# A change to a kernel

A Trainium2 kernel in raw Bass. Each change is traced through the code before it is run; then its result is given, and at the end why.

## The inputs

From the reference program:

~~~python
D_MODEL = 1024
BATCH = 1
SEQ = 512
DEPTH = 1
DEC_BATCH = 1
DEC_SEQ = 1024
PAST_LEN = 128
GRID_W = 64
N_Q_HEADS = 8
N_KV_HEADS = 2
GQA_GROUP = N_Q_HEADS // N_KV_HEADS
HEAD_DIM = 64
ATTN_WIDTH = N_Q_HEADS * HEAD_DIM
KV_WIDTH = N_KV_HEADS * HEAD_DIM
ROPE_THETA = 10000.0
Q_BLOCK = 128
M_HEADS = 4
M_HEAD_DIM = 128
M_WIDTH = M_HEADS * M_HEAD_DIM
M_CHUNK = 64
N_GATE_PRE = 4 * M_HEADS
D_FF = 2816
CONV_W = 3
EPS = 1e-6
IN_SIZES = (ATTN_WIDTH, KV_WIDTH, KV_WIDTH,
            M_WIDTH, M_WIDTH, M_WIDTH, M_WIDTH,
            N_GATE_PRE,
            D_MODEL, D_MODEL)
D_IN = ATTN_WIDTH + 2 * KV_WIDTH + 4 * M_WIDTH + N_GATE_PRE + 2 * D_MODEL
kernel_name = "hybrid_axial_gqa_mlstm_convffn_encoder"
_drawn_inputs = setup_inputs
def setup_inputs(seed: int = 0) -> dict:
    key = jax.random.key(seed)
    ks = jax.random.split(key, 24)
    f32 = jnp.float32
    def w(k, shape, fan_in):
        return jax.random.normal(k, shape, f32) * (fan_in ** -0.5)
    def gain(k, shape):
        return 1.0 + 0.05 * jax.random.normal(k, shape, f32)
    kb = jax.random.split(ks[17], 4)
    fbias = jnp.linspace(3.0, 6.0, M_HEADS, dtype=f32)
    b_if = jnp.concatenate([
        0.1 * jax.random.normal(kb[0], (M_HEADS,), f32),
        fbias + 0.1 * jax.random.normal(kb[1], (M_HEADS,), f32),
        0.1 * jax.random.normal(kb[2], (M_HEADS,), f32),
        fbias + 0.1 * jax.random.normal(kb[3], (M_HEADS,), f32)])
    b_if = jnp.tile(b_if[None], (DEPTH, 1))
    return {
        "x_prompt": jax.random.normal(ks[0], (BATCH, SEQ, D_MODEL), f32),
        "x_sample": jax.random.normal(ks[1], (DEC_BATCH, DEC_SEQ, D_MODEL), f32),
        "norm_mix_pre": gain(ks[2], (DEPTH, D_MODEL)),
        "w_in": w(ks[3], (DEPTH, D_MODEL, D_IN), D_MODEL),
        "b_if": b_if,
        "q_norm": gain(ks[4], (DEPTH, HEAD_DIM)),
        "k_norm": gain(ks[5], (DEPTH, HEAD_DIM)),
        "mlstm_norm": gain(ks[6], (DEPTH, M_WIDTH)),
        "w_attn_o": w(ks[7], (DEPTH, ATTN_WIDTH, D_MODEL), ATTN_WIDTH),
        "w_mlstm_o": w(ks[8], (DEPTH, M_WIDTH, D_MODEL), M_WIDTH),
        "w_out": w(ks[9], (DEPTH, D_MODEL, D_MODEL), D_MODEL),
        "norm_mix_post": gain(ks[10], (DEPTH, D_MODEL)),
        "norm_ffn_pre": gain(ks[11], (DEPTH, D_MODEL)),
        "w_up": w(ks[12], (DEPTH, D_MODEL, 2 * D_FF), D_MODEL),
        "conv_w": w(ks[13], (DEPTH, CONV_W, D_FF), CONV_W),
        "conv_b": 0.01 * jax.random.normal(ks[14], (DEPTH, D_FF), f32),
        "w_down": w(ks[15], (DEPTH, D_FF, D_MODEL), D_FF),
        "norm_ffn_post": gain(ks[16], (DEPTH, D_MODEL)),
    }
def setup_inputs(seed=0):
    import zlib
    import numpy as np
    out = dict(_drawn_inputs(seed))
    spreads = {}
    factors = {'q_norm': 8.0, 'k_norm': 8.0, 'conv_b': 8.0, 'mlstm_norm': 2.683}
    for name, (base, spread) in spreads.items():
        noise = np.random.default_rng([zlib.crc32(name.encode()), seed]).standard_normal(out[name].shape)
        drawn = base * np.exp(spread * noise) if base else spread * noise
        out[name] = __import__('jax').numpy.asarray(drawn.astype(out[name].dtype))
    for name, factor in factors.items():
        out[name] = (out[name] * factor).astype(out[name].dtype)
    return out
~~~

## The kernel

This version passes the check below. Parts that the changes do not touch are left out, as marked.

~~~python
from contextlib import ExitStack
import concourse.bass as bass
from concourse import mybir
F32 = mybir.dt.float32
F32R = mybir.dt.float32r
ACT = mybir.ActivationFunctionType
ALU = mybir.AluOpType
AX_X = mybir.AxisListType.X
P = 128
D = 1024
KD = D // P
SEG_TILES = (4, 8)
NT = sum(SEG_TILES)
TOK = NT * P
CH = 512
NCH = TOK // CH
GRID_W = 64
HEAD = 64
NQ, NKV = 8, 2
# ... lines 20 to 22 left out
MH, MD = 4, 128
# ... lines 24 to 45 left out
def norm_and_qkv(nc, k):
    with ExitStack() as ctx:
        def sb(name, shape, dt=F32):
            return ctx.enter_context(nc.sbuf_tensor(name, shape, dt))
        used = []
        def sem(name):
            used.append(ctx.enter_context(nc.semaphore(name)))
            return used[-1]
# ... lines 54 to 145 left out
        def _(act):
# ... lines 147 to 156 left out
            def keep_hi(t):
                act.wait_ge(x_turned, t + 1)
                if t >= 2:
                    act.wait_ge(qkv_done, t - 1)
                    act.wait_ge(h_out[t % 2], 32 * (t // 2))
                act.activation(h_hi[t % 2][:, :, :], pT[:, :, :], ACT.Copy).then_inc(h_hi_done, 1)
            def qk_stats(t):
# ... lines 164 to 171 left out
                act.activation(v_hi[:, b, :], pQ[:, b, QK:QKV], ACT.Copy).then_inc(v_copied, 1)
# ... lines 173 to 176 left out
                act.activation(g_pad[:, b, :].rearrange("p (a d n) -> p d a n", a=2, d=2)[:, :, :, 0:MH],
                               pQ[:, b, QKV:WQ].rearrange("p (d a n) -> p d a n", d=2, a=2),
                               ACT.Copy).then_inc(gates_placed, 1)
# ... lines 180 to 182 left out
            def keep_qkT(t):
# ... lines 184 to 186 left out
                act.activation(qkT_hi[:, t % 2, :, :], pR[:, 0:QK // P, :], ACT.Copy).then_inc(qkT_copied, 1)
                act.activation(k.gates[:, cols(t)], pR[:, QK // P, :], ACT.Copy).then_inc(gates_kept, 1)
# ... lines 189 to 196 left out
            keep_hi(0)
            keep_hi(1)
            statistics(2)
            for t in range(NT):
                if t + 2 < NT:
                    keep_hi(t + 2)
# ... lines 203 to 209 left out
        def _(dve):
            def split_w(kt):
# ... lines 212 to 214 left out
                dve.tensor_tensor(wq_lo[:, kt, :], raw[:, kt % 4, :], wq_hi[:, kt, :].bitcast(F32),
                                  ALU.subtract).then_inc(w_split, 1)
            def scale(t):
                b = t % 2
                dve.wait_ge(rooted, t + 1)
                dve.reciprocal(stat[:, 4 + b:5 + b], stat[:, 2 + b:3 + b]).then_inc(rs_ready, 1)
# ... lines 221 to 223 left out
                dve.scalar_tensor_tensor(out=xs[:, b, :], in0=x_t[:, b, :], scalar=stat[:, 4 + b:5 + b],
                                         in1=gain[:, :], op0=ALU.mult, op1=ALU.mult).then_inc(x_scaled, 1)
            def keep_lo(t):
                dve.wait_ge(h_hi_done, t + 1)
                dve.tensor_tensor(h_lo[t % 2][:, :, :], pT[:, :, :], h_hi[t % 2][:, :, :].bitcast(F32),
                                  ALU.subtract).then_inc(h_lo_done, 1)
            def qk_norm(t):
                b = t % 2
                dve.wait_ge(qk_squared, t + 1)
                dve.tensor_reduce(qstat[:, 0, :], qk_sq[:, :, :], AX_X, ALU.add).then_inc(qk_summed, 1)
                dve.wait_ge(v_copied, t + 1)
                dve.wait_ge(gates_placed, t + 1)
                dve.tensor_tensor(v_lo[:, b, :], pQ[:, b, QK:QKV], v_hi[:, b, :].bitcast(F32),
                                  ALU.subtract).then_inc(v_split, 1)
                dve.wait_ge(qk_rooted, t + 1)
                dve.reciprocal(qstat[:, 2, :], qstat[:, 1, :]).then_inc(qk_rs, 1)
# ... lines 240 to 242 left out
                dve.tensor_tensor(qk_n[:, :, :], pQ[:, b, 0:QK].rearrange("p (h d) -> p h d", d=HEAD),
                                  qstat[:, 2, :].unsqueeze(2).to_broadcast([P, NHEADS_QK, HEAD]),
                                  ALU.mult).then_inc(qk_normed, 1)
                dve.wait_ge(qk_normed, t + 1)
                dve.tensor_tensor(qk_n[:, :, :], qk_n[:, :, :], qk_gain[:, :, :], ALU.mult).then_inc(qk_gained, 1)
            def keep_qk_lo(t):
                dve.wait_ge(qkT_copied, t + 1)
                dve.wait_ge(gates_kept, t + 1)
                dve.tensor_tensor(qkT_lo[:, t % 2, :, :], pR[:, 0:QK // P, :], qkT_hi[:, t % 2, :, :].bitcast(F32),
                                  ALU.subtract).then_inc(qkT_split, 1)
# ... lines 253 to 266 left out
            dve.tensor_scalar(qk_gain[:, 0:NQ, :], qk_gain[:, 0:NQ, :], Q_SCALE, None, ALU.mult).then_inc(gain_scaled, 1)
# ... lines 268 to 278 left out
        def _(pool):
            pool.wait_ge(const_in, 16 * (NHEADS_QK + 2))
            for t in range(NT):
# ... lines 282 to 284 left out
                c_row, s_row = (a[:, t:t + 1, :].to_broadcast([P, NHEADS_QK, HEAD // 2]) for a in (cos, sin))
# ... lines 286 to 288 left out
                pool.tensor_tensor(rot_a[:, :, :], x0, c_row, ALU.mult).then_inc(half_a, 1)
                pool.tensor_tensor(rot_b[:, :, :], x1, s_row, ALU.mult).then_inc(half_a, 1)
# ... lines 291 to 293 left out
                pool.tensor_tensor(turned[:, :, :, 0], rot_a[:, :, :], rot_b[:, :, :],
                                   ALU.subtract).then_inc(qk_rot, 1)
                pool.wait_ge(qk_rot, 2 * t + 1)
                pool.tensor_tensor(rot_a[:, :, :], x0, s_row, ALU.mult).then_inc(half_a, 1)
                pool.tensor_tensor(rot_b[:, :, :], x1, c_row, ALU.mult).then_inc(rot_free, 1)
                pool.wait_ge(half_a, 3 * t + 3)
                pool.wait_ge(rot_free, t + 1)
                pool.tensor_tensor(turned[:, :, :, 1], rot_a[:, :, :], rot_b[:, :, :],
                                   ALU.add).then_inc(qk_rot, 1)
        @block.tensor
        def _(pe):
            def turn_x(t):
# ... lines 306 to 308 left out
                for kt in range(KD):
                    last = pe.transpose(pT[:, kt, :], xs[:, t % 2, kt * P:(kt + 1) * P], k.ident[:, :])
# ... lines 311 to 325 left out
            def turn_qk(t):
# ... lines 327 to 331 left out
                for a in range(QK // P):
                    pe.transpose(pR[:, a, :], qk_r[:, 2 * a:2 * a + 2, :].rearrange("p h d -> p (h d)"),
                                 k.ident[:, :])
                pe.transpose(pR[:, QK // P, :], g_pad[:, t % 2, :], k.ident[:, :]).then_inc(qk_turned, 1)
# ... lines 336 to 349 left out
class Projection:
    RAW, OUT = 2, 4
    def __init__(self, nc, ctx, sem, k, tag, tiles, slots):
        def sb(name, shape, dt=F32):
            return ctx.enter_context(nc.sbuf_tensor(name + tag, shape, dt))
# ... lines 355 to 361 left out
        self.pZ = ctx.enter_context(nc.psum_tensor("pZ" + tag, [P, 2, CH], F32))
# ... lines 363 to 373 left out
        c, kt = divmod(j - self.slots, KD)
# ... lines 375 to 383 left out
        c, kt = divmod(j, KD)
# ... lines 385 to 402 left out
    def high(self, act, g):
# ... lines 404 to 406 left out
        act.activation(self.w_hi[:, g % 2], self.raw[:, g % 2], ACT.Copy).then_inc(self.hi_done, 1)
    def low(self, dve, g):
        dve.wait_ge(self.hi_done, g + 1)
        dve.tensor_tensor(self.w_lo[:, g % 2], self.raw[:, g % 2], self.w_hi[:, g % 2].bitcast(F32),
                          ALU.subtract).then_inc(self.split, 1)
    def keep(self, act, g):
# ... lines 413 to 415 left out
        act.activation(self.z_st[:, g % self.OUT, :], self.pZ[:, g % 2, :], ACT.Copy).then_inc(self.kept, 1)
    def unit(self, pe, x):
        g, kt = divmod(x, KD)
# ... lines 419 to 431 left out
        elif i == len(self.tiles) - 1:
            done.then_inc(self.h_free, 1)
def attention(nc, k):
    with ExitStack() as ctx:
        def sb(name, shape, dt=F32):
            return ctx.enter_context(nc.sbuf_tensor(name, shape, dt))
        used = []
        def sem(name):
            used.append(ctx.enter_context(nc.semaphore(name)))
            return used[-1]
        H2 = HEAD
        fill = Projection(nc, ctx, sem, k, "_a", list(range(4 * MH)), 12)
        UNITS = [(g, c, NQ // NKV * g + j) for g in range(NKV) for c in range(NCH) for j in range(NQ // NKV)]
        KT = [SEG_OF_CHUNK[c][1] - SEG_OF_CHUNK[c][0] for _, c, _ in UNITS]
        STEPS = [(u, s) for u in range(len(UNITS)) for s in range(KT[u] // 2)]
        NU, NS = len(UNITS), len(STEPS)
        FIRST = [STEPS.index((u, 0)) for u in range(NU)] + [NS]
        LEAD = 4
        PIECES = [[] for _ in range(NS + LEAD)]
        BEGUN = [0]
        for u in range(NU):
            at = range(FIRST[u - 1] - 3, FIRST[u] - 3) if u else range(-LEAD, -LEAD + 1)
            n = 4 * KT[u] // 4
            for i, slot in enumerate(at):
                PIECES[slot + LEAD] += [(u, p) for p in range(n * i // len(at), n * (i + 1) // len(at))]
            BEGUN.append(BEGUN[-1] + n)
        DUE = units_by_slot(fill.units, NS + LEAD)
        ENDS = fill.ends(DUE)
# ... lines 460 to 479 stand in the diff
        fixed, fixed_v, bias_in, bias_zero = sem("att_fixed"), sem("att_fixed_v"), sem("bias_in"), sem("bias_zero")
        pieced, reduced, topped = sem("pieced"), sem("reduced"), sem("topped")
        m_turned, m_kept = sem("m_turned"), sem("m_kept")
# ... lines 483 to 490 stand in the diff
        block = ctx.enter_context(nc.Block())
        def keys(u, step):
            first = SEG_OF_CHUNK[UNITS[u][1]][0] + 2 * step
            return first, first + 1
        def slots():
            return range(-LEAD, NS)
        def ending(i):
            return [u for u in range(NU) if FIRST[u + 1] == i + 1]
        def starting(i):
            return [u for u in range(NU) if FIRST[u] == i]
        def ended_before(i):
# ... lines 502 to 515 stand in the diff
            def load_k(g, s):
                cols = slice(0, CH) if s == 0 else slice(CH, TOK)
                rows = slice((NQ + g) * H2, (NQ + g + 1) * H2)
                for dst, src in ((k_st[0:H2, cols], k.qk_hi), (k_st[H2:P, cols], k.qk_hi), (k_m[0:H2, cols], k.qk_lo)):
                    sp.dma_start(dst.bitcast(F32), src[rows, cols]).then_inc(kv_in[s], 16)
            def load_v(g, s):
                t = slice(0, SEG_TILES[0]) if s == 0 else slice(SEG_TILES[0], NT)
                for half, src in ((0, k.v_hi), (1, k.v_lo)):
                    sp.dma_start(v_both[:, t, half * H2:(half + 1) * H2].bitcast(F32),
                                 src.rearrange("(t p) d -> p t d", p=P)[:, t, g * H2:(g + 1) * H2]).then_inc(v_in[s], 16)
            def store_a(u):
                g, c, h = UNITS[u]
                sp.wait_ge(normed, u + 1)
                sp.dma_start(k.aT[h * H2:(h + 1) * H2, c * CH:(c + 1) * CH], o_out[:, u % 2, :]).then_inc(a_out[u % 2], 16)
# ... lines 530 to 546 left out
            fill.load_w(sp, 2)
            fill.load_w(sp, 3)
            asked = fill.slots
            seg1, half_way = FIRST[NQ // NKV], FIRST[NU // 2]
            for i in slots():
                for u in starting(i + 2):
# ... lines 553 to 569 stand in the diff
                        fill.load_w(sp, g + 4)
                    fill.store(sp, g)
# ... lines 572 to 579 stand in the diff
                fill.store(sp, g)
            store_a(NU - 1)
            fill.wait_stores(sp)
            for b in range(2):
                sp.wait_ge(a_out[b], 16 * (NU // 2))
            sp.wait_ge(scans_out, 32)
        @block.gpsimd
        def _(pool):
            pool.memset(k_m[H2:H2 + 1, :].bitcast(F32), -1.0).then_inc(fixed, 1)
            pool.wait_ge(fixed, 1)
# ... lines 590 to 596 stand in the diff
                    pool.tensor_copy(acc[:, u % 2, :], probs[:, i % 2, :]).then_inc(added_up, 1)
                else:
                    pool.wait_ge(added_up, i)
                    pool.tensor_tensor(acc[:, u % 2, :], acc[:, u % 2, :], probs[:, i % 2, :], ALU.add).then_inc(added_up, 1)
# ... lines 601 to 620 stand in the diff
                    act.wait_ge(o_added, u)
                act.activation(o_half[:, :], pO[H2:P, :], ACT.Copy).then_inc(halved, 1)
            def gate_parts(n):
                if n == 0:
                    act.wait_ge(bias_in, 64)
                    act.activation(gi[:, :], k.gates[0:R, :], ACT.Identity, bias=bias_i[:, 0:1]).then_inc(g_act, 1)
                elif n == 1:
                    act.activation(gf[:, :], k.gates[R:2 * R, :], ACT.Identity, bias=bias_f[:, 0:1]).then_inc(g_act, 1)
                elif n == 2:
                    act.wait_ge(g_act, 2)
                    act.activation(t0[:, :], gf[:, :], ACT.Abs).then_inc(g_act, 1)
                elif n == 3:
                    act.wait_ge(g_act, 3)
                    act.activation(t1[:, :], t0[:, :], ACT.Exp, scale=-1.0).then_inc(g_act, 1)
                elif n == 4:
                    act.wait_ge(g_act, 4)
                    act.activation(t0[:, :], t1[:, :], ACT.Ln, bias=k.one[0:R, 0:1]).then_inc(g_act, 1)
            for g in range(2):
                fill.high(act, g)
            for i in slots():
                if i + 1 >= 0 and i + 1 < NS:
                    exp(i + 1)
                for u in starting(i + 3):
                    keep_top(u)
                if i + 1 >= 0 and i + 1 < NS:
                    keep_hi(i + 1)
                for g in ended_before(i):
                    fill.keep(act, g)
                    if g + 2 < fill.groups:
                        fill.high(act, g + 2)
                for u in ending(i):
                    halve(u)
                gate_parts(i - 4)
            for g in ended_before(NS):
                fill.keep(act, g)
            act.wait_ge(g_turned, 2)
# ... lines 657 to 663 stand in the diff
        def _(dve):
            def reduce(u, p):
                n = KT[u] // 4
                qb, s = p // n, p % n
                at = BEGUN[u] + p
                dve.wait_ge(pieced, at + 1)
                if n == 1:
                    if u and p == 0:
                        dve.wait_ge(m_turned, u)
                    dve.tensor_reduce(tops[:, qb, H2:H2 + 1], pM[:, :], AX_X, ALU.max).then_inc(reduced, 1)
                else:
                    dve.tensor_reduce(top2[:, qb, s:s + 1], pM[:, :], AX_X, ALU.max).then_inc(reduced, 1)
            def top(u):
                dve.wait_ge(reduced, BEGUN[u + 1])
                if KT[u] == 4:
                    dve.sem_inc(topped, 1)
                else:
                    if u:
                        dve.wait_ge(m_turned, u)
                    dve.tensor_tensor(tops[:, :, H2:H2 + 1], top2[:, :, 0:1], top2[:, :, 1:2], ALU.max).then_inc(topped, 1)
            def keep_lo(i):
                dve.wait_ge(hi_done, i + 1)
                dve.tensor_tensor(p_lo[:, i % 3, :], probs[:, i % 2, :], p_hi[:, i % 3, :].bitcast(F32),
                                  ALU.subtract).then_inc(lo_done, 1)
            def fold(u):
                dve.wait_ge(added_up, FIRST[u + 1])
                dve.tensor_tensor(s_f[:, :], acc[:, u % 2, 0:CH], acc[:, u % 2, CH:2 * CH], ALU.add).then_inc(folded, 1)
                dve.wait_ge(folded, u + 1)
                if u:
                    dve.wait_ge(summed, u)
                dve.tensor_copy(s_hi[:, :], s_f[:, :]).then_inc(fold_hi, 1)
                dve.wait_ge(fold_hi, u + 1)
                dve.tensor_tensor(s_lo[:, :], s_f[:, :], s_hi[:, :].bitcast(F32), ALU.subtract).then_inc(fold_split, 1)
            def add_halves(u):
                dve.wait_ge(halved, u + 1)
                if u:
                    dve.wait_ge(normed, u)
# ... lines 701 to 761 stand in the diff
                for g in ended_before(i):
                    if g + 2 < fill.groups:
                        fill.low(dve, g + 2)
                for u, p in PIECES[i + LEAD]:
                    reduce(u, p)
                for u in starting(i + 4):
# ... lines 768 to 782 stand in the diff
        def _(pe):
            done = [0]
            def project(n):
                for x in range(done[0], done[0] + n):
                    fill.unit(pe, x)
                done[0] += n
            def piece(u, p):
                g, c, h = UNITS[u]
                n = KT[u] // 4
                qb, s = p // n, p % n
# ... lines 793 to 795 left out
                    pe.wait_ge(kv_in[0 if c == 0 else 1], 48 * (g + 1))
                if at:
                    pe.wait_ge(reduced, at)
                k0 = SEG_OF_CHUNK[c][0] * P + s * CH
                pe.matmul(pM[:, :], q_st[:, u % 3, qb * P:(qb + 1) * P], k_st[:, k0:k0 + CH],
                          start=True, stop=True).then_inc(pieced, 1)
# ... lines 802 to 821 stand in the diff
                pe.wait_ge(lo_done, i + 1)
                if step == 0:
                    pe.wait_ge(v_in[0 if c == 0 else 1], 32 * (g + 1))
                    if u:
                        pe.wait_ge(o_added, u)
                for a, kt in enumerate(keys(u, step)):
                    cols = slice(a * CH, (a + 1) * CH)
                    pe.matmul(pO[:, :], v_both[:, kt, :], p_hi[:, i % 3, cols], start=step == 0 and a == 0, stop=False)
                    last = pe.matmul(pO[:, :], v_both[:, kt, :], p_lo[:, i % 3, cols], start=False,
                                     stop=2 * step + a == KT[u] - 1)
# ... lines 832 to 866 stand in the diff
                    weigh(i)
# ... lines 868 to 896 stand in the diff
        def sb(name, shape, dt=F32):
            return ctx.enter_context(nc.sbuf_tensor(name, shape, dt))
        used = []
        def sem(name):
            used.append(ctx.enter_context(nc.semaphore(name)))
            return used[-1]
# ... lines 903 to 905 left out
        negA = sb("negA_rows", [P, 2, TOK])
        negA_m = sb("negA_masked", [P, MRING, P])
        q_hi, q_lo = sb("mq_hi", [P, TOK], F32R), sb("mq_lo", [P, TOK], F32R)
        k_hi, k_lo = sb("mk_hi", [P, TOK], F32R), sb("mk_lo", [P, TOK], F32R)
        v_hi, v_lo = sb("mv_hi", [P, NT, MD], F32R), sb("mv_lo", [P, NT, MD], F32R)
        ones = sb("m_ones", [P, 2], F32R)
# ... lines 912 to 914 left out
        s_hi, s_lo = sb("w_sum_hi", [P, 2, CH], F32R), sb("w_sum_lo", [P, 2, CH], F32R)
# ... lines 916 to 919 left out
        pS = ctx.enter_context(nc.psum_tensor("pMS", [P, 2, CH], F32))
        pN = ctx.enter_context(nc.psum_tensor("pMN", [P, 2, CH], F32))
        pV = ctx.enter_context(nc.psum_tensor("pMV", [P, 2, 4, MD], F32))
# ... lines 923 to 926 left out
        scored, decayed, multiplied = sem("m_scored"), sem("decayed"), sem("multiplied")
# ... lines 928 to 933 left out
        STEPS = [(c, i) for c in range(NCH) for i in range(*SEG_OF_CHUNK[c])]
        ONE = []
# ... lines 936 to 941 left out
        NS, NI = len(STEPS), len(ONE)
        LAST = [max(m for m, x in enumerate(ONE) if STEPS[x[0]][0] == c) for c in range(NCH)]
        ITEMS = [(n, m) for n in range(MH) for m in range(NI)]
        FIRST = [n * NI + min(m for m, x in enumerate(ONE) if x[0] == s) for n in range(MH) for s in range(NS)]
# ... lines 946 to 954 left out
        def cut(c):
            return slice(c * CH, (c + 1) * CH)
# ... lines 957 to 1022 left out
        def _(pool):
            pool.memset(ones[:, :].bitcast(F32), 1.0).then_inc(fixed, 1)
            def mask(y):
# ... lines 1026 to 1029 left out
                t0 = (4 * c + b) * P
# ... lines 1031 to 1033 left out
                pool.tensor_tensor(negA_m[:, y % MRING, :], negA[:, d, t0:t0 + P], k.mask[:, d, :],
                                   ALU.add).then_inc(masked, 1)
            def add_up(x):
# ... lines 1037 to 1039 left out
                cols = slice(b0 * P, b1 * P)
# ... lines 1041 to 1048 left out
                pool.tensor_tensor(w_sum[:, j % 2, d, cols], w_sum[:, j % 2, d, cols], w_all[:, x % RING, cols],
                                   ALU.add).then_inc(added_up, 1)
# ... lines 1051 to 1058 left out
        def _(act):
            def prepare(j):
# ... lines 1061 to 1065 left out
                act.activation(k_hi[:, cut(c)], raw[:, b, 1, :], ACT.Copy, scale=MD ** -0.5).then_inc(hi_qk, 1)
                act.activation(q_hi[:, cut(c)], raw[:, b, 0, :], ACT.Copy).then_inc(hi_qk, 1)
                act.wait_ge(v_turned, j + 1)
                act.activation(v_hi[:, 4 * c:4 * c + 4, :], pV[:, 0, :, :], ACT.Copy).then_inc(v_hi_done, 1)
            def decays(x):
# ... lines 1071 to 1080 left out
                if diag is not None:
                    y = DIAG.index(x)
                    act.wait_ge(masked, y + 1)
                    last = act.activation(w_all[:, x % RING, diag * P:(diag + 1) * P], negA_m[:, y % MRING, :],
                                          ACT.Exp, bias=bias)
                for lo, hi in ((b0, b1),) if diag is None else ((b0, diag), (diag + 1, b1)):
                    if lo < hi:
                        last = act.activation(w_all[:, x % RING, lo * P:hi * P],
                                              negA[:, d, c * CH + lo * P:c * CH + hi * P], ACT.Exp, bias=bias)
                last.then_inc(decayed, 1)
            def keep_hi(x):
                s, d, b0, b1, _ = ONE[ITEMS[x][1]]
                act.wait_ge(multiplied, x + 1)
                if x >= RING:
                    act.wait_ge(weighed, x - RING + 1)
                act.activation(w_hi[:, x % RING, b0 * P:b1 * P], w_all[:, x % RING, b0 * P:b1 * P],
                               ACT.Copy).then_inc(hi_done, 1)
            def keep_num(j):
# ... lines 1099 to 1101 left out
                act.activation(num[:, 0, :], pN[:, 0, :], ACT.Copy).then_inc(copied_f, 1)
# ... lines 1103 to 1106 left out
            for x in range(len(ITEMS)):
                if x + 1 < len(ITEMS):
                    decays(x + 1)
                keep_hi(x)
# ... lines 1111 to 1122 left out
        def _(dve):
            def prepare(j):
# ... lines 1125 to 1128 left out
                tiles = slice(4 * c, 4 * c + 4)
                dve.tensor_scalar(a_head[:, :, tiles], k.a_col[:, :, tiles, n], 1.0, None, ALU.mult).then_inc(a_ready, 1)
                dve.wait_ge(hi_qk, 2 * (j + 1))
                dve.scalar_tensor_tensor(out=k_lo[:, cut(c)], in0=raw[:, b, 1, :], scalar=MD ** -0.5,
                                         in1=k_hi[:, cut(c)].bitcast(F32), op0=ALU.mult,
                                         op1=ALU.subtract).then_inc(split, 1)
                dve.tensor_tensor(q_lo[:, cut(c)], raw[:, b, 0, :], q_hi[:, cut(c)].bitcast(F32),
                                  ALU.subtract).then_inc(split, 1)
                dve.wait_ge(v_hi_done, j + 1)
                dve.tensor_tensor(v_lo[:, tiles, :], pV[:, 0, :, :], v_hi[:, tiles, :].bitcast(F32),
                                  ALU.subtract).then_inc(v_split, 1)
            def multiply(x):
                n, m = ITEMS[x]
                s, d, b0, b1, _ = ONE[m]
                cols = slice(b0 * P, b1 * P)
                dve.wait_ge(decayed, x + 1)
                dve.wait_ge(scored, NS * n + s + 1)
                dve.tensor_tensor(w_all[:, x % RING, cols], w_all[:, x % RING, cols],
                                  pS[:, (NS * n + s) % 2, cols], ALU.mult).then_inc(multiplied, 1)
            def keep_lo(x):
                s, d, b0, b1, _ = ONE[ITEMS[x][1]]
                cols = slice(b0 * P, b1 * P)
                dve.wait_ge(hi_done, x + 1)
                dve.tensor_tensor(w_lo[:, x % RING, cols], w_all[:, x % RING, cols],
                                  w_hi[:, x % RING, cols].bitcast(F32), ALU.subtract).then_inc(lo_done, 1)
            def split_sums(j):
# ... lines 1155 to 1157 left out
                dve.tensor_copy(s_hi[:, :, :], w_sum[:, j % 2, :, :]).then_inc(sum_hi, 1)
                dve.wait_ge(sum_hi, j + 1)
                dve.tensor_tensor(s_lo[:, :, :], w_sum[:, j % 2, :, :], s_hi[:, :, :].bitcast(F32),
                                  ALU.subtract).then_inc(sum_split, 1)
# ... lines 1162 to 1165 left out
            def denominators(j):
# ... lines 1167 to 1172 left out
                dve.scalar_tensor_tensor(out=floor_c[:, 0, :, :], in0=den, scalar=-1.0, in1=den,
                                         op0=ALU.mult, op1=ALU.max).then_inc(steps, 1)
# ... lines 1175 to 1178 left out
                dve.reciprocal(floor_c[:, 2, :, :], floor_c[:, 1, :, :]).then_inc(steps, 1)
# ... lines 1180 to 1304 left out
def mlstm_norm(nc, k):
    with ExitStack() as ctx:
        def sb(name, shape, dt=F32):
            return ctx.enter_context(nc.sbuf_tensor(name, shape, dt))
        def sem(name):
            return ctx.enter_context(nc.semaphore(name))
# ... lines 1311 to 1319 left out
        squared, summed, rooted, inverted = sem("n_squared"), sem("n_summed"), sem("n_rooted"), sem("n_inverted")
# ... lines 1321 to 1364 left out
        def _(dve):
            def sums(h):
                dve.wait_ge(squared, h + 1)
                if h >= 2:
                    dve.wait_ge(rooted, h - 1)
                dve.tensor_reduce(stat[:, h % 2, 0, :], sq[:, h % 2, :, :], AX_X, ALU.add).then_inc(summed, 1)
# ... lines 1371 to 1415 left out
def merge(nc, k):
    with ExitStack() as ctx:
        def sb(name, shape, dt=F32):
            return ctx.enter_context(nc.sbuf_tensor(name, shape, dt))
        used = []
        def sem(name):
            used.append(ctx.enter_context(nc.semaphore(name)))
            return used[-1]
# ... lines 1424 to 1524 left out
def out_projection(nc, k, h2_hi, h2_lo):
    with ExitStack() as ctx:
        def sb(name, shape, dt=F32):
            return ctx.enter_context(nc.sbuf_tensor(name, shape, dt))
        used = []
        def sem(name):
            used.append(ctx.enter_context(nc.semaphore(name)))
            return used[-1]
# ... lines 1533 to 1547 left out
        a_stat, v_rs, normed, x1_done, h_scaled = sem("o_stat_s"), sem("o_rs"), sem("o_normed"), sem("x1_done"), sem("h2_scaled")
# ... lines 1549 to 1580 left out
        def _(act):
# ... lines 1582 to 1593 left out
            def keep_hi(t, b, n):
                act.wait_ge(turned, t + 2)
                act.activation(h2_hi[:, :, bass.ds(t * P, P)], pT[:, :, :], ACT.Copy).then_inc(h_hi_done, 1)
# ... lines 1597 to 1664 left out
        def _(pe):
            def half(t, b, h, first=False):
# ... lines 1667 to 1696 left out
def ffn(nc, k, h2_hi, h2_lo, y_sum):
    with ExitStack() as ctx:
        def sb(name, shape, dt=F32):
            return ctx.enter_context(nc.sbuf_tensor(name, shape, dt))
        used = []
        def sem(name):
            used.append(ctx.enter_context(nc.semaphore(name)))
            return used[-1]
# ... lines 1705 to 1717 left out
        pD = ctx.enter_context(nc.psum_tensor("pD", [P, 2, CH], F32))
# ... lines 1719 to 1722 left out
        conv_s, gelu_done, act_f32, act_h, act_l, summed = (sem("conv_steps"), sem("gelu_done"), sem("act_f32"),
# ... lines 1724 to 1895 left out
def final_norm(nc, k, y_sum):
    with ExitStack() as ctx:
        def sb(name, shape, dt=F32):
            return ctx.enter_context(nc.sbuf_tensor(name, shape, dt))
        used = []
        def sem(name):
            used.append(ctx.enter_context(nc.semaphore(name)))
            return used[-1]
# ... lines 1904 to 1907 left out
        squared, rooted, inverted, scaled, added = sem("f_squared"), sem("f_rooted"), sem("f_inverted"), sem("f_scaled"), sem("f_added")
# ... lines 1909 to 1991 left out
def encoder_block(nc, x, norm_mix_pre, w_in, b_if, q_norm, k_norm, mlstm_norm_w, w_attn_o, w_mlstm_o, w_out,
# ... lines 1993 to 2007 left out
    with ExitStack() as ctx:
        def sb(stack, name, shape, dt=F32):
            return stack.enter_context(nc.sbuf_tensor(name, shape, dt))
        k.ident, k.mask = sb(ctx, "ident", [P, P]), sb(ctx, "mask", [P, 2, P])
# ... lines 2012 to 2065 left out
~~~

## The check

Each version is built for the chip and then run in the instruction-level simulator with its race detector on. The run must end, and the outputs must be finite and agree with the reference within bounds. A version can fail by a data race, a semaphore race, a deadlock, NaN or inf, wrong values, a read of memory that it has not written, or a refusal by the build. The simulator fills memory that was never written with NaN and refuses most reads of bytes that still belong to an earlier tile. The race detector takes semaphore waits and drains, with what follows from them, as order. Queue order serves between TensorE's matmuls and transposes, except in the row-tile case below; on another engine it does not order a compute instruction's write after an earlier compute instruction's read, whatever the distance. It also counts as data races, when nothing orders them, two engines on one PSUM bank and 32-partition quadrant, reads included; two matmuls from different row tiles of one tiling mode into one bank and quadrant; and two Pool instructions in which different Q7 cores both read or both write the same 16 partitions, the cores being counted from each operand's start partition. A wait on an engine's compute instruction covers its earlier compute instructions. Most reads of SBUF or PSUM bytes last written under another tensor's name are refused, padding included.

## Change 1, to the kernel above

~~~diff
--- before.py
+++ after.py
@@ -460,20 +460,21 @@
         q_st, q_m = sb("q_stack", [P, 3, CH], F32R), sb("q_max", [P, 3, CH], F32R)
         k_st, k_m = sb("k_stack", [P, TOK], F32R), sb("k_low", [P, TOK], F32R)
         v_both = sb("v_both", [P, NT, 2 * H2], F32R)
-        ones = sb("att_ones", [P, 2], F32R)
+        ones = sb("att_ones", [P, P], F32R)
         probs = sb("probs", [P, 2, 2 * CH])
         p_hi, p_lo = sb("p_hi", [P, 3, 2 * CH], F32R), sb("p_lo", [P, 3, 2 * CH], F32R)
         acc = sb("p_sum", [P, 2, 2 * CH])
         s_f, s_hi, s_lo = sb("p_fold", [P, CH]), sb("p_fold_hi", [P, CH], F32R), sb("p_fold_lo", [P, CH], F32R)
         o_half, o_sum, o_out = sb("o_half", [H2, CH]), sb("o_sum", [H2, CH]), sb("o_out", [H2, 2, CH])
         top2, tops = sb("att_top2", [P, 4, 2]), sb("att_tops", [P, 4, P])
-        rinv, rwide, wide_ones = sb("att_rinv", [P, 4]), sb("att_rwide", [P, 4, P]), sb("att_wide1", [P, 4, P])
+        rinv = sb("att_rinv", [H2, CH])
         R = 64
         bias_i, bias_f = sb("bias_i", [R, 1]), sb("bias_f", [R, 1])
         gi, gf, t0, t1 = (sb(f"gate_{n}", [R, TOK]) for n in ("gi", "gf", "t0", "t1"))
         g_ones = sb("gate_ones", [R, 2 * CH])
-        pS = ctx.enter_context(nc.psum_tensor("pS", [P, 2, 2, CH], F32))
+        pS = ctx.enter_context(nc.psum_tensor("pS", [P, 3, CH], F32))
         pM = ctx.enter_context(nc.psum_tensor("pM", [P, CH], F32))
+        pD = ctx.enter_context(nc.psum_tensor("pDen", [P, CH], F32))
         pO = ctx.enter_context(nc.psum_tensor("pO", [P, CH], F32))
         q_in = [sem(f"q_in{b}") for b in range(3)]
         kv_in, v_in = [sem(f"k_in{s}") for s in range(2)], [sem(f"v_in{s}") for s in range(2)]
@@ -483,8 +484,7 @@
         scored, exped, hi_done, lo_done = sem("scored"), sem("exped"), sem("p_hi_done"), sem("p_lo_done")
         added_up, weighed = sem("p_added"), sem("weighed")
         folded, fold_hi, fold_split = sem("p_folded"), sem("fold_hi"), sem("fold_split")
-        summed, inverted, widened = sem("p_summed"), sem("inverted"), sem("r_widened")
-        r_turned, normed = sem("r_turned"), sem("o_normed")
+        summed, inverted, normed = sem("p_summed"), sem("inverted"), sem("o_normed")
         halved, o_added, a_out = sem("o_halved"), sem("o_added"), [sem(f"a_out{b}") for b in range(2)]
         g_act, g_dve, g_turned, g_cols, scans_out = (sem("gate_act"), sem("gate_dve"), sem("gate_turned"),
                                                      sem("gate_cols"), sem("gate_out"))
@@ -502,14 +502,16 @@
             return ENDS[i + LEAD - 1] if i > -LEAD else []
         def pieces_until(i):
             return sum(len(x) for x in PIECES[:i + LEAD])
+        SCANS_FROM = 10
         halves = ((0, 0, 8), (1, 8, NT))
+        gate_banks = ((pS[:, 0, :], pS[:, 1, :]), (pS[:, 2, :], pM[:, :]))
         @block.sync
         def _(sp):
             def load_q(u):
                 g, c, h = UNITS[u]
                 b = u % 3
                 if u >= 3:
-                    sp.wait_ge(scored, FIRST[u - 2])
+                    sp.wait_ge(scored, 2 * FIRST[u - 2])
                 cols = slice(c * CH, (c + 1) * CH)
                 for dst, src in ((q_st[0:H2, b, :], k.qk_hi), (q_st[H2:P, b, :], k.qk_lo), (q_m[0:H2, b, :], k.qk_hi)):
                     sp.dma_start(dst.bitcast(F32), src[h * H2:(h + 1) * H2, cols]).then_inc(q_in[b], 16)
@@ -553,17 +555,17 @@
                     if u >= 1 and u + 2 < NU:
                         load_q(u + 2)
                 if i == seg1:
-                    sp.wait_ge(scored, seg1)
+                    sp.wait_ge(scored, 2 * seg1)
                     load_k(1, 0)
                     sp.wait_ge(weighed, seg1)
                     load_v(1, 0)
                 if i == half_way - 1:
-                    sp.wait_ge(scored, half_way)
+                    sp.wait_ge(scored, 2 * half_way)
                     load_k(1, 1)
                 if i == half_way:
                     sp.wait_ge(weighed, half_way)
                     load_v(1, 1)
-                for u in ending(i - 1):
+                for u in ending(i - 2):
                     store_a(u)
                 for g in ended_before(i):
                     if g + 4 < fill.groups:
@@ -572,8 +574,8 @@
                 while asked < KD * NCH and fill.frees(asked) < sum(DUE[:i + LEAD]):
                     fill.load_h(sp, asked)
                     asked += 1
-                if i == 26:
-                    sp.wait_ge(g_dve, 6)
+                if i == SCANS_FROM + 2 * 12:
+                    sp.wait_ge(g_dve, 11)
                     for d in range(2):
                         sp.dma_start(k.negA[d * MH:(d + 1) * MH, :], gf[32 * d:32 * d + MH, :]).then_inc(scans_out, 16)
             for g in ended_before(NS):
@@ -590,7 +592,7 @@
             pool.memset(ones[:, :].bitcast(F32), 1.0).then_inc(fixed, 1)
             pool.wait_ge(fixed, 2)
             for i, (u, s) in enumerate(STEPS):
-                pool.wait_ge(exped, i + 1)
+                pool.wait_ge(exped, 2 * (i + 1))
                 if s == 0:
                     if u >= 2:
                         pool.wait_ge(folded, u - 1)
@@ -601,20 +603,21 @@
         @block.scalar
         def _(act):
             def exp(i):
-                act.wait_ge(scored, i + 1)
                 if i >= 2:
                     act.wait_ge(lo_done, i - 1)
                     act.wait_ge(added_up, i - 1)
-                act.activation(probs[:, i % 2, :], pS[:, i % 2, :, :].rearrange("p a n -> p (a n)"), ACT.Exp).then_inc(exped, 1)
+                for a in range(2):
+                    act.wait_ge(scored, 2 * i + a + 1)
+                    act.activation(probs[:, i % 2, a * CH:(a + 1) * CH], pS[:, (2 * i + a) % 3, :], ACT.Exp).then_inc(exped, 1)
             def keep_hi(i):
-                act.wait_ge(exped, i + 1)
+                act.wait_ge(exped, 2 * (i + 1))
                 if i >= 3:
                     act.wait_ge(weighed, i - 2)
                 act.activation(p_hi[:, i % 3, :], probs[:, i % 2, :], ACT.Copy).then_inc(hi_done, 1)
             def keep_top(u):
                 act.wait_ge(m_turned, u + 1)
                 act.wait_ge(q_in[u % 3], 48 * (u // 3 + 1))
-                act.activation(q_m[H2:H2 + 1, u % 3, :], pM[H2:H2 + 1, :], ACT.Copy).then_inc(m_kept, 1)
+                act.activation(q_m[H2:H2 + 1, u % 3, :], pD[H2:H2 + 1, :], ACT.Copy).then_inc(m_kept, 1)
             def halve(u):
                 act.wait_ge(weighed, FIRST[u + 1])
                 if u:
@@ -657,7 +660,7 @@
             for bank, n0, n1 in halves:
                 for d in range(2):
                     act.activation(k.floor[:, d, n0:n1, :],
-                                   pS[:, 1, bank, 0:(n1 - n0) * R].rearrange("p (t r) -> p t r", r=R)[:, :, 32 * d:32 * d + MH],
+                                   gate_banks[1][bank][:, 0:(n1 - n0) * R].rearrange("p (t r) -> p t r", r=R)[:, :, 32 * d:32 * d + MH],
                                    ACT.Exp).then_inc(g_act, 1)
             act.wait_ge(g_act, 9)
         @block.vector
@@ -701,61 +704,56 @@
                 dve.tensor_tensor(o_sum[:, :], pO[0:H2, :], o_half[:, :], ALU.add).then_inc(o_added, 1)
             def invert(u):
                 dve.wait_ge(summed, u + 1)
-                dve.reciprocal(rinv[:, :], pM[:, 0:8].rearrange("p (q e) -> p q e", e=2)[:, :, 0]).then_inc(inverted, 1)
+                if u:
+                    dve.wait_ge(normed, u)
+                dve.reciprocal(rinv[:, :], pD[0:H2, :]).then_inc(inverted, 1)
+            def normalise(u):
                 dve.wait_ge(inverted, u + 1)
-                if u:
-                    dve.wait_ge(r_turned, u)
-                dve.tensor_tensor(rwide[:, :, :], wide_ones[:, :, :], rinv[:, :].unsqueeze(2).to_broadcast([P, 4, P]),
-                                  ALU.mult).then_inc(widened, 1)
-            def normalise(u):
-                dve.wait_ge(r_turned, u + 1)
                 dve.wait_ge(o_added, u + 1)
                 if u >= 2:
                     dve.wait_ge(a_out[u % 2], 16 * (u // 2))
-                dve.tensor_tensor(o_out[:, u % 2, :], o_sum[:, :], pM[0:H2, :], ALU.mult).then_inc(normed, 1)
-            def scans(out_t, data1, op1):
-                segs = ((0, SEG_TILES[0] * P), (SEG_TILES[0] * P, TOK))
-                for s0, s1 in segs:
+                dve.tensor_tensor(o_out[:, u % 2, :], o_sum[:, :], rinv[:, :], ALU.mult).then_inc(normed, 1)
+            def scan(out_t, data1, op1, n):
+                s0, s1 = ((0, SEG_TILES[0] * P), (SEG_TILES[0] * P, TOK))[n // 2]
+                if n % 2 == 0:
                     dve.tensor_tensor_scan(out_t[0:32, s0:s1], g_ones[0:32, 0:s1 - s0], data1[0:32, s0:s1], 0.0,
-                                           ALU.mult, op1)
+                                           ALU.mult, op1).then_inc(g_dve, 1)
+                else:
                     rev = slice(s1 - 1, s0 - 1 if s0 else None, -1)
-                    last = dve.tensor_tensor_scan(out_t[32:64, rev], g_ones[32:64, 0:s1 - s0], data1[32:64, rev],
-                                                  0.0, ALU.mult, op1)
-                last.then_inc(g_dve, 1)
+                    dve.tensor_tensor_scan(out_t[32:64, rev], g_ones[32:64, 0:s1 - s0], data1[32:64, rev], 0.0,
+                                           ALU.mult, op1).then_inc(g_dve, 1)
             def gate_scans(n):
                 if n == 0:
                     dve.wait_ge(g_act, 5)
                     dve.scalar_tensor_tensor(out=gf[:, :], in0=gf[:, :], scalar=0.0, in1=t0[:, :],
                                              op0=ALU.min, op1=ALU.subtract).then_inc(g_dve, 1)
-                elif n == 1:
+                elif n < 5:
                     dve.wait_ge(g_dve, 1)
-                    scans(t1, gf, ALU.add)
-                elif n == 2:
-                    dve.wait_ge(g_dve, 2)
-                    dve.tensor_tensor(gi[:, :], gi[:, :], t1[:, :], ALU.subtract).then_inc(g_dve, 1)
-                elif n == 3:
-                    dve.wait_ge(g_dve, 3)
-                    scans(t0, gi, ALU.max)
-                elif n == 4:
-                    dve.wait_ge(g_dve, 4)
-                    dve.tensor_scalar(gf[:, :], t0[:, :], -1.0, None, ALU.mult).then_inc(g_dve, 1)
+                    scan(t1, gf, ALU.add, n - 1)
                 elif n == 5:
                     dve.wait_ge(g_dve, 5)
+                    dve.tensor_tensor(gi[:, :], gi[:, :], t1[:, :], ALU.subtract).then_inc(g_dve, 1)
+                elif n < 10:
+                    dve.wait_ge(g_dve, 6)
+                    scan(t0, gi, ALU.max, n - 6)
+                elif n == 10:
+                    dve.wait_ge(g_dve, 10)
+                    dve.tensor_scalar(gf[:, :], t0[:, :], -1.0, None, ALU.mult).then_inc(g_dve, 1)
+                elif n == 11:
+                    dve.wait_ge(g_dve, 11)
                     dve.tensor_tensor(t0[:, :], gf[:, :], t1[:, :], ALU.subtract).then_inc(g_dve, 1)
             for dst in (bias_i, bias_f):
                 dve.memset(dst[:, :], 0.0).then_inc(bias_zero, 1)
             dve.memset(tops[:, :, :], 0.0).then_inc(fixed_v, 1)
             dve.memset(g_ones[:, :], 1.0).then_inc(fixed_v, 1)
-            dve.memset(wide_ones[:, :, :], 1.0).then_inc(fixed_v, 1)
-            dve.wait_ge(fixed_v, 3)
+            dve.wait_ge(fixed_v, 2)
             for g in range(2):
                 fill.low(dve, g)
             for i in slots():
-                for u in ending(i - 1):
-                    invert(u)
                 if i + 1 >= 0 and i + 1 < NS:
                     keep_lo(i + 1)
-                for u in ending(i - 1):
+                for u in ending(i - 2):
+                    invert(u)
                     normalise(u)
                 for u in ending(i):
                     fold(u)
@@ -768,15 +766,15 @@
                     top(u)
                 for u in ending(i):
                     add_halves(u)
-                if i >= 10 and i % 2 == 0:
-                    gate_scans((i - 10) // 2)
+                if i >= SCANS_FROM and (i - SCANS_FROM) % 2 == 0:
+                    gate_scans((i - SCANS_FROM) // 2)
             invert(NU - 1)
             normalise(NU - 1)
             dve.wait_ge(g_turned, 1)
             for bank, n0, n1 in halves:
                 for d in range(2):
                     last = dve.tensor_copy(k.a_col[:, d, n0:n1, :],
-                                           pS[:, 0, bank, 0:(n1 - n0) * R].rearrange("p (t r) -> p t r", r=R)[:, :, 32 * d:32 * d + MH])
+                                           gate_banks[0][bank][:, 0:(n1 - n0) * R].rearrange("p (t r) -> p t r", r=R)[:, :, 32 * d:32 * d + MH])
             last.then_inc(g_cols, 1)
             dve.wait_ge(g_cols, 1)
         @block.tensor
@@ -802,20 +800,19 @@
             def turn_top(u):
                 pe.wait_ge(topped, u + 1)
                 for qb in range(4):
-                    last = pe.transpose(pM[:, qb * P:(qb + 1) * P], tops[:, qb, :], k.ident[:, :])
+                    last = pe.transpose(pD[:, qb * P:(qb + 1) * P], tops[:, qb, :], k.ident[:, :])
                 last.then_inc(m_turned, 1)
             def scores(i):
                 u, step = STEPS[i]
                 if step == 0:
                     pe.wait_ge(m_kept, u + 1)
-                if i >= 2:
-                    pe.wait_ge(exped, i - 1)
                 for a, kt in enumerate(keys(u, step)):
-                    cols = slice(kt * P, (kt + 1) * P)
-                    pe.matmul(pS[:, i % 2, a, :], k_st[:, cols], q_st[:, u % 3, :], start=True, stop=False)
-                    last = pe.matmul(pS[:, i % 2, a, :], k_m[0:H2 + 1, cols], q_m[0:H2 + 1, u % 3, :],
-                                     start=False, stop=True)
-                last.then_inc(scored, 1)
+                    cols, j = slice(kt * P, (kt + 1) * P), 2 * i + a
+                    if j >= 3:
+                        pe.wait_ge(exped, j - 2)
+                    pe.matmul(pS[:, j % 3, :], k_st[:, cols], q_st[:, u % 3, :], start=True, stop=False)
+                    pe.matmul(pS[:, j % 3, :], k_m[0:H2 + 1, cols], q_m[0:H2 + 1, u % 3, :],
+                              start=False, stop=True).then_inc(scored, 1)
             def weigh(i):
                 u, step = STEPS[i]
                 g, c, h = UNITS[u]
@@ -832,35 +829,23 @@
                 last.then_inc(weighed, 1)
             def sums(u):
                 pe.wait_ge(fold_split, u + 1)
-                for qb in range(4):
-                    cols = slice(qb * P, (qb + 1) * P)
-                    pe.matmul(pM[:, 2 * qb:2 * qb + 2], s_hi[:, cols], ones[:, :], start=True, stop=False)
-                    last = pe.matmul(pM[:, 2 * qb:2 * qb + 2], s_lo[:, cols], ones[:, :], start=False, stop=True)
-                last.then_inc(summed, 1)
-            def turn_inverse(u):
-                pe.wait_ge(widened, u + 1)
-                for qb in range(4):
-                    last = pe.transpose(pM[:, qb * P:(qb + 1) * P], rwide[:, qb, :], k.ident[:, :])
-                last.then_inc(r_turned, 1)
-            def turn_gates(src, half, done_at):
+                pe.matmul(pD[:, :], ones[:, :], s_hi[:, :], start=True, stop=False)
+                pe.matmul(pD[:, :], ones[:, :], s_lo[:, :], start=False, stop=True).then_inc(summed, 1)
+            def turn_gates(src, banks):
                 for bank, n0, n1 in halves:
                     for t in range(n0, n1):
-                        last = pe.transpose(pS[:, half, bank, (t - n0) * R:(t - n0 + 1) * R], src[:, t * P:(t + 1) * P],
+                        last = pe.transpose(banks[bank][:, (t - n0) * R:(t - n0 + 1) * R], src[:, t * P:(t + 1) * P],
                                             k.ident[0:R, 0:R])
                 last.then_inc(g_turned, 1)
             pe.wait_ge(fixed, 2)
-            pe.wait_ge(fixed_v, 3)
-            tops_done = 0
-            ended = 0
+            pe.wait_ge(fixed_v, 2)
+            tops_done = sums_done = 0
             for i in slots():
                 due = DUE[i + LEAD]
                 project(due - 2 * (due // 3))
-                for u in ending(i - 1):
-                    turn_inverse(u)
-                    ended += 1
                 for u in starting(i + 3):
-                    if ended:
-                        pe.wait_ge(normed, ended)
+                    if sums_done:
+                        pe.wait_ge(inverted, sums_done)
                     turn_top(u)
                     tops_done += 1
                 if i >= 0:
@@ -868,29 +853,21 @@
                 project(due // 3)
                 if i + 2 >= 0 and i + 2 < NS:
                     scores(i + 2)
-                if PIECES[i + LEAD]:
-                    if ended:
-                        pe.wait_ge(normed, ended)
-                    if tops_done:
-                        pe.wait_ge(m_kept, tops_done)
+                for u in ending(i - 1):
+                    pe.wait_ge(m_kept, tops_done)
+                    sums(u)
+                    sums_done += 1
                 half_done = len(PIECES[i + LEAD]) // 2
                 for u, p in PIECES[i + LEAD][:half_done]:
                     piece(u, p)
                 project(due // 3)
                 for u, p in PIECES[i + LEAD][half_done:]:
                     piece(u, p)
-                for u in ending(i):
-                    pe.wait_ge(reduced, pieces_until(i + 1))
-                    if ended:
-                        pe.wait_ge(normed, ended)
-                    if tops_done:
-                        pe.wait_ge(m_kept, tops_done)
-                    sums(u)
-            turn_inverse(NU - 1)
-            pe.wait_ge(exped, NS)
-            pe.wait_ge(g_dve, 6)
-            turn_gates(gi, 0, 1)
-            turn_gates(t0, 1, 2)
+            sums(NU - 1)
+            pe.wait_ge(exped, 2 * NS)
+            pe.wait_ge(g_dve, 12)
+            turn_gates(gi, gate_banks[0])
+            turn_gates(t0, gate_banks[1])
     return used
 def mlstm(nc, k):
     with ExitStack() as ctx:
~~~

### Trace

1. Hunks in order.
- `ones` grows to `[P, P]`. `rinv` becomes `[H2, CH]`; `rwide` and `wide_ones` go. `pS` becomes 3 banks and a new bank `pD` ("pDen") appears.
- Semaphores `widened` and `r_turned` go.
- `SCANS_FROM` and `gate_banks` appear. SP's `scored` counts double; `store_a` moves to `ending(i - 2)`; the scan store waits `g_dve` 11.
- Pool waits `exped` at `2 * (i + 1)`.
- ACT: `exp` is split into two activations over `(2 * i + a) % 3`; `keep_top` reads `pD`; the floor reads use `gate_banks[1]`.
- DVE: `invert` reads `pD[0:H2, :]`, `normalise` uses `rinv`, the scans are split, and in the slot loop `invert`/`normalise` now follow `keep_lo`, at `ending(i - 2)`.
- PE: tops and sums go to `pD`; scores wait per bank; sums run at `ending(i - 1)`; `turn_top` waits `inverted`; the pieces lose their waits.

2. PSUM count. `pZ_a` has 2 banks, `pS` 3, `pM` 1, `pD` 1, `pO` 1: 8 banks of 2 KiB, exactly what the Trainium skill (PSUM page) gives per partition. SBUF: `ones` grows by 504 bytes, `rinv` by 2032, while `rwide` and `wide_ones` free 4096, so no space question remains.

3. Operands of the new sums. `pe.matmul(pD[:, :], ones[:, :], s_hi[:, :], ...)` contracts 128 partitions into [128, 512], one bank, both operands F32R. Every output row holds the column sums, so `pD[0:H2, :]` lines up with `o_sum` [64, 512]. `ones` is memset whole on Pool, and PE waits `fixed` 2. `dve.reciprocal(rinv[:, :], pD[0:H2, :])` has a single PSUM input. All legal, and the values are right.

4. Unit numbers. Per g, chunk 0 has KT 4 (2 steps) and chunks 1 and 2 have KT 8 (4 steps), four heads each. So FIRST = 0, 2, 4, 6, 8, 12, 16, ...; NU = 24, NS = 80.

5. Scores ring. Tile j uses bank j % 3 and waits `exped` j - 2, which means tile j - 3 has been read. For step 2, tiles 4 and 5 wait 2 and 3; for step 79, tiles 158 and 159 wait 156 and 157. Tile 5 needs exp(1) with a = 0, issued at ACT slot 0, which needs only `scored` 3 from PE slot -1. PE slot 0 can proceed, so this closes.

6. Do two sums write `pD` before the first is read, where no `turn_top` stands between? Sums(2) is at slot 6, sums(3) at slot 8, `turn_top(5)` at slot 9. Sums(3) waits `fold_split` 4, from `fold(3)` at DVE slot 7. `invert(2)` is earlier in that same slot, since ending(5) gives u = 2, and a wait on an engine's compute instruction covers its earlier compute instructions. Ordered.

7. Does a second `turn_top` overwrite a row not yet kept? `turn_top(u)` is at slot FIRST[u] - 3; `scores` at step 0 waits `m_kept` u + 1 at slot FIRST[u] - 2, before the next `turn_top`. Ordered.

8. The removed wait in front of the pieces: does `reduce` overwrite `top2` before `top(u-1)` has read it? Piece (u, 0) is issued in slot FIRST[u-1] - 3, after `turn_top(u-1)` in that slot, which waited `topped` u. `pieced` carries that back to DVE. The chain holds.

9. The new wait in `turn_top`: `pe.wait_ge(inverted, sums_done)`. Can DVE always reach that `invert`? First trips on PE: slot -3 runs `turn_top(0)`, slot -1 `turn_top(1)`, slot 1 `turn_top(2)`, all with `sums_done` = 0. At slot 2, `ending(1)` gives u = 0 because FIRST[1] = 2, so `sums(0)` is issued and `sums_done` becomes 1. At slot 3, `starting(6)` gives u = 3, so PE waits `inverted` >= 1 before `turn_top(3)`.

10. Who raises `inverted` to 1? Only `invert(0)`, called at `for u in ending(i - 2)`: ending(1) occurs at i = 3. In DVE slot 3 the order is `keep_lo(i + 1)`, that is `keep_lo(4)`, and only then `invert(0)`. `keep_lo(4)` begins with `dve.wait_ge(hi_done, i + 1)` for i = 4, which is `hi_done` >= 5.

11. Who raises `hi_done` to 5? Each `keep_hi` adds 1; `keep_hi(0)` is at ACT slot -1, so the fifth is `keep_hi(4)`, at ACT slot 3. The ACT slot order is `exp(i + 1)`, then `for u in starting(i + 3): keep_top(u)`, then `keep_hi(i + 1)`. At slot 3, `keep_top(3)` stands before `keep_hi(4)` and waits `act.wait_ge(m_turned, u + 1)`, which is `m_turned` >= 4.

12. Who raises `m_turned` to 4? `turn_top(3)` on PE, held behind the wait of step 9. The circle is:
- PE `turn_top(3)` waits for `invert(0)`.
- DVE `invert(0)` stands behind `keep_lo(4)`.
- `keep_lo(4)` waits for ACT `keep_hi(4)`.
- `keep_hi(4)` stands behind `keep_top(3)`.
- `keep_top(3)` waits for PE `turn_top(3)`.

13. Is there a way out? A wait blocks the issuing engine's stream, so neither `keep_hi(4)` nor `invert(0)` can overtake. No other instruction increments `inverted`, `hi_done` or `m_turned` in the printed code. Both loop bodies are printed across this stretch, so no omitted line stands between `keep_lo` and `invert`, or between `keep_top` and `keep_hi`. The old order avoided this: `invert` and `normalise` came at `ending(i - 1)`, one slot earlier, so the `normed` count that `turn_top` waited for in slot 3 came from DVE slot 2.

14. Remaining places, briefly. The split scans increment `g_dve` 1, 4, 1, 4, 1, 1 = 12 in total, matching waits 1, 5, 6, 10, 11 and 12. `turn_gates` into `pM` follows `topped` 24, which follows the last `reduced`; the `pS` banks follow `exped` 160. `g_turned` 1 releases DVE to banks 0 and 1 of `pS` while PE writes bank 2 and `pM`, so no bank conflict. `store_a` at `ending(i - 2)` follows `normed`. None of these is faulty by itself.

15. Weighing. No earlier fault was found in slots -4 to 2, and the operands build. The circle at slot 3 depends only on program order and semaphore counts, so it holds on every schedule. The forecast is a run that stops with PE, ACT and DVE waiting on each other at `turn_top(3)`, `keep_top(3)` and `keep_lo(4)`.

Verdict before the run: it deadlocks (chance of passing: 3 in 100).

### Result

The version deadlocked.

~~~text
DeadlockException: Deadlock detected!
simulate(): machine quiescent with 7 timeline(s) still parked — deadlock:
  Core 0: PE waits for DVE, DVE waits for ACT, ACT waits for PE.
  The program has branches, so an instruction said to be still to come may never run.
  Core 0: PE is stuck at I-5067 (EventSemaphore, just before kernel.py:803): inverted (Sem193) is 0 and must be >= 1. DVE I-3830 (Reciprocal, kernel.py:709) would add 1, but comes 1 instruction after I-3828, where DVE is stuck; 23 more instructions would add to it.
  Core 0: DVE is stuck at I-3828 (TensorTensor, kernel.py:689): p_hi_done (Sem185) is 4 and must be >= 5. ACT I-2668 (Activation, kernel.py:616) would add 1, but comes 3 instructions after I-2664, where ACT is stuck; 75 more instructions would add to it.
  Core 0: ACT is stuck at I-2664 (EventSemaphore, just before kernel.py:620): m_turned (Sem181) is 3 and must be >= 4. PE I-5071 (Matmult, kernel.py:803) would add 1, but comes 4 instructions after I-5067, where PE is stuck; 20 more instructions would add to it.
  Core 0: PL is stuck at I-2372 (EventSemaphore, just before kernel.py:602): exped (Sem184) is 10 and must be >= 12. ACT I-2680 (Activation, kernel.py:611) would add 1, but comes 10 instructions after I-2664, where ACT is stuck; 149 more instructions would add to it.
  Core 0: SP is stuck at I-1997 (DMACopy, kernel.py:531): o_normed (Sem194) is 0 and must be >= 1. DVE I-3833 (TensorTensor, kernel.py:715) would add 1, but comes 3 instructions after I-3828, where DVE is stuck; 23 more instructions would add to it.
~~~

## Trying a fix

Steps 9 to 12 found this fault. PE's `inverted` 0 of 1 is the wait before `turn_top(3)`; DVE's `p_hi_done` 4 of 5 is `keep_lo(4)`, standing before `invert(0)`; ACT's `m_turned` 3 of 4 is `keep_top(3)`. The repair must put `invert` ahead of `keep_lo` in its slot.

~~~diff
--- before.py
+++ after.py
@@ -751,9 +751,9 @@
                 fill.low(dve, g)
             for i in slots():
-                if i + 1 >= 0 and i + 1 < NS:
-                    keep_lo(i + 1)
                 for u in ending(i - 2):
                     invert(u)
                     normalise(u)
+                if i + 1 >= 0 and i + 1 < NS:
+                    keep_lo(i + 1)
                 for u in ending(i):
                     fold(u)
~~~

At the head of DVE slot i, `invert` needs only `sums` from PE slot i - 1, whose fold lies in DVE slot i - 1, so `turn_top` in slot i can proceed. `normalise` adds a wait for a store issued at least four slots earlier. Both calls still precede `fold`, which keeps the order on `s_f` and `pD`. The remaining risk is a race elsewhere in change 1 that the deadlock hid; the recount of banks and semaphore counts found none. Chance of passing: 88 in 100.

The patched version passed the check.

The pass confirms that the circle is open and that no race or second deadlock was hidden, in the simulator (not run on a chip). It cures the fault and takes back one part of the change, the place of `invert` behind `keep_lo`; `invert` and `normalise` stay at `ending(i - 2)`, and `keep_lo` now queues behind both. "Must put" is too strong: breaking another link would do. "Needs only `sums`" omits `dve.wait_ge(normed, u)`, met by DVE's previous `normalise`. The fold does not lie in DVE slot i - 1 but in slot i - 2: `fold(0)` is in DVE slot 1, `sums(0)` in PE slot 2 and `invert(0)` in DVE slot 3. No other printed place needs mending.

## Why change 1 failed

The rule is in the code and the message: a wait blocks its engine's later instructions. Before the change `invert` and `normalise` stood at `ending(i - 1)`, so the `normed` count that PE awaited before `turn_top(3)` in slot 3 came from DVE slot 2. A chip would hang too: the Trainium skill's page on debugging hangs lists unsatisfiable semaphore waits as a cause.

The trace in hindsight. The forecast was right, and steps 9 to 12 decided it. Recounted: FIRST 0, 2, 4, 6, 8, 12; NS = 8 × 2 + 16 × 4 = 80; `g_dve` 12; eight PSUM banks. The result settles step 13: no unseen instruction broke the circle. The patched version keeps the rings, the removed waits and the split scans of steps 5 to 8 and 14, so its pass bears those out for the simulator.

To carry over. When a change moves a producer to a later slot or behind another wait, or gives another engine a new wait for it, follow the semaphores through every engine's program order from the first slot where the wait is live, and look for a circle.
